# A change to a kernel

A Trainium2 kernel in raw Bass. Each change is traced through the code before it is run; then its result is given, and at the end why.

## The inputs

From the reference program:

~~~python
D_MODEL = 1024
BATCH = 1
SEQ = 1024
DEPTH = 2
GRID_W = 64
N_META = 16
EPS = 1e-6
ATTN_HEADS = 8
ATTN_KV_HEADS = 2
HEAD_DIM = 128
KV_REP = ATTN_HEADS // ATTN_KV_HEADS
ROPE_AXIS_DIM = HEAD_DIM // 2
ROPE_THETA = 10000.0
Q_BLOCK = 128
ATTN_WIDTH = ATTN_HEADS * HEAD_DIM
KV_WIDTH = ATTN_KV_HEADS * HEAD_DIM
S5_WIDTH = D_MODEL
S5_GROUP = 16
S5_GROUPS = S5_WIDTH // S5_GROUP
S5_STATE = 64
EVEN_IN_WIDTH = 2 * ATTN_WIDTH + 2 * KV_WIDTH + 2 * S5_WIDTH
EVEN_SPLITS = (ATTN_WIDTH, ATTN_WIDTH + KV_WIDTH, ATTN_WIDTH + 2 * KV_WIDTH,
               2 * ATTN_WIDTH + 2 * KV_WIDTH, 2 * ATTN_WIDTH + 2 * KV_WIDTH + S5_WIDTH)
MLSTM_WIDTH = 2 * D_MODEL
MLSTM_HEADS = 8
MLSTM_HEAD_V = MLSTM_WIDTH // MLSTM_HEADS
MLSTM_HEAD_QK = MLSTM_HEAD_V // 2
CONV_W = 5
CHUNK = 64
PAD_FRONT = CHUNK - N_META
NEG_BIG = -1e9
N_EVEN = (DEPTH + 1) // 2
N_ODD = DEPTH // 2
kernel_name = 'hybrid_attn_s5_mlstm_encoder'
~~~

The reference program's inputs, by name, type and shape:

~~~text
x: float32 [1, 1024, 1024]
meta_tokens: float32 [16, 1024]
norm_pre: float32 [2, 1024]
norm_post: float32 [2, 1024]
w_in_even: float32 [1, 1024, 4608]
q_norm: float32 [1, 128]
k_norm: float32 [1, 128]
ssm_a_re: float32 [1, 2, 64, 64]
ssm_a_im: float32 [1, 2, 64, 64]
ssm_log_dt: float32 [1, 2, 64]
ssm_b_re: float32 [1, 2, 64, 64, 16]
ssm_b_im: float32 [1, 2, 64, 64, 16]
ssm_c_re: float32 [1, 2, 64, 16, 64]
ssm_c_im: float32 [1, 2, 64, 16, 64]
ssm_d: float32 [1, 1024]
w_glu: float32 [1, 1024, 1024]
b_glu: float32 [1, 1024]
w_out_even: float32 [1, 2048, 1024]
w_in_odd: float32 [1, 1024, 4096]
conv_w: float32 [1, 5, 2048]
conv_b: float32 [1, 2048]
w_q: float32 [1, 8, 256, 128]
w_k: float32 [1, 8, 256, 128]
w_v: float32 [1, 8, 256, 256]
w_igate: float32 [1, 2, 2048, 8]
b_igate: float32 [1, 2, 8]
w_fgate: float32 [1, 2, 2048, 8]
b_fgate: float32 [1, 2, 8]
w_ogate: float32 [1, 2048, 2048]
b_ogate: float32 [1, 2048]
head_norm: float32 [1, 2048]
mlstm_skip: float32 [1, 2048]
w_out_odd: float32 [1, 2048, 1024]
~~~

## The kernel

This version passes the check below. Parts that the changes do not touch are left out, as marked.

~~~python
from contextlib import ExitStack, contextmanager
import math
import numpy as np
import concourse.bass as bass
from concourse import mybir
D = 1024
L = 1040
META = 16
P = 128
KC = D // P
HEADS, KV, HD = 8, 2, 128
G, GP, NS = 64, 16, 64
# ... lines 13 to 16 left out
MH, MV, MK = 8, 256, 128
CONV = 5
GRID_W = 64
EPS = 1e-6
# ... lines 21 to 27 left out
PIECES = [(0, 264), (264, 512), (776, 264)]
# ... lines 29 to 41 left out
class Signal:
    def __init__(self, sem, per=1, credit=0):
        self.sem, self.per, self.credit = sem, per, credit
    def start(self, eng):
        eng.sem_inc(self.sem, self.credit)
    def wait(self, eng, i, k):
        eng.wait_ge(self.sem, i * self.per + (k + self.credit))
class Steps:
    def __init__(self, eng, sem):
        self.eng, self.sem, self.n, self.base = eng, sem, 0, 0
# ... lines 52 to 56 left out
    def free(self, instruction):
        instruction.then_inc(self.sem, 1)
        self.n += 1
        return instruction
    @contextmanager
    def loop(self, count, per):
        before = self.n
# ... lines 64 to 68 left out
def trunk(nc, a, out):
    outer = ExitStack()
    Stage.finished = []
    with outer:
        top = Stage(nc, outer)
# ... lines 74 to 76 left out
        d = dict(
# ... lines 78 to 80 left out
            sz=dram("sz", 2 * KC, P, L), cz=dram("cz", 2 * KC, P, L), qk=dram("qk", MH, 2, P, L),
# ... lines 82 to 99 left out
        sz_stored, cz_stored = ([low.sem(f"{n}_stored{b}") for b in range(2)] for n in ("sz", "cz"))
# ... lines 101 to 127 left out
        with ExitStack() as with_h:
            sh = Stage(nc, with_h)
            h = [sh.sb(n, [P, KC, L], F32R) for n in ("h_hi", "h_lo")]
            units, count = odd_units()
# ... lines 132 to 150 left out
class Stage:
    count = 0
# ... lines 153 to 155 left out
    def sb(self, name, shape, dtype=F32):
        Stage.count += 1
        return self.stack.enter_context(self.nc.sbuf_tensor(f"{name}_{Stage.count}", shape, dtype))
    def ps(self, name, columns):
        Stage.count += 1
        return self.stack.enter_context(self.nc.psum_tensor(f"{name}_{Stage.count}", [P, columns], F32))
    def sem(self, name):
        Stage.count += 1
        self.sems.append(self.nc.alloc_semaphore(f"{name}_{Stage.count}"))
        return self.sems[-1]
# ... lines 166 to 168 left out
def stage(nc):
    with ExitStack() as stack:
        s = Stage(nc, stack)
        yield s
        Stage.finished += s.sems
        if len(Stage.finished) > 100:
            nc.clear_and_free_semaphores(Stage.finished)
            nc.all_engine_barrier()
            Stage.finished = []
def rows_of(region):
    return region[:, PO:PO + L]
# ... lines 180 to 220 stand in the diff
    def __init__(self, nc, s, units, raw, loaded, tiles=None):
        assert units % 2 == 0
        self.nc, self.units = nc, units
        self.tiles = tiles or (KC,) * units
        self.raw, self.loaded = raw, loaded
# ... lines 226 to 229 left out
    def load(self, sp, i, u, source):
        self.split.wait(sp, i, 2 * (u - 1))
        half = self.tiles[u] // 2
        for part in range(2):
            tiles = slice(part * half, (part + 1) * half)
            sp.dma_start(self.raw[:, u % 2, tiles, :], source[:, tiles, :]).then_inc(self.loaded[u % 2][part], 16)
    def split_all(self, gp, turns, ones):
        self.split.start(gp)
        do = Steps(gp, self.steps)
        with do.loop(turns, 2 * self.units) as i:
            for u in range(self.units):
                b, half = u % 2, self.tiles[u] // 2
                for part in range(2):
                    gp.wait_ge(self.loaded[b][part], i * (8 * self.units) + 16 * (u // 2 + 1))
# ... lines 244 to 269 left out
    ROWS.append((sum(n for _, n in ROWS), _m))
# ... lines 271 to 273 left out
def load_rows(sp, a, dst, off, m, sem):
    if off < META:
        sp.dma_start(dst[0:META - off, :], a["meta_tokens"][off:META, :]).then_inc(sem, 16)
        sp.dma_start(dst[META - off:m, :], a["x"][0:off + m - META, :]).then_inc(sem, 16)
        return 32
    sp.dma_start(dst[0:m, :], a["x"][off - META:off - META + m, :]).then_inc(sem, 16)
    return 16
def project_rows(nc, a, d, c, w_out, cat, layer, tiles, given, stored, out=None, h=None, then=None, then_sums=None):
    HK, SL, HQ = KC, 3, 2
    NQ = HK // HQ
    NTL = len(tiles)
# ... lines 285 to 288 left out
    NORMS = 2 if more else 1
    with stage(nc) as s:
# ... lines 291 to 294 left out
        part = early = s.sb("part", [P, 2, D])
# ... lines 296 to 298 left out
        stat = s.sb("stat", [P, NTL, NORMS, 3])
# ... lines 300 to 313 left out
        made = s.sem("rows_made")
        scaled, turned = s.sem("rows_scaled"), s.sem("rows_turned")
# ... lines 316 to 323 left out
        with nc.Block() as block:
            @block.sync
            def _(sp):
# ... lines 327 to 337 left out
                for sem, count in given["ready"][0]:
                    sp.wait_ge(sem, count)
# ... lines 340 to 356 left out
                for sem, count in given["ready"][1]:
                    sp.wait_ge(sem, count)
# ... lines 359 to 383 left out
                    sp.dma_start(early[0:m, b, :], d["part"][t, 0:m, :]).then_inc(tile_loaded[b], 16)
# ... lines 385 to 390 left out
                for t, (off, m) in enumerate(tiles):
                    sp.wait_ge(made, t + 1)
                    dst = d["res"][off:off + m, :] if more else out[off - META:off - META + m, :]
# ... lines 394 to 400 left out
            def _(gp):
                for at in range(2 * HK):
                    if at == HK // 2:
                        for sem, count in given["ready"][1]:
                            gp.wait_ge(sem, count)
                    gp.wait_ge(wh_done, at + 1)
                    for n in range(2):
                        cols = slice(n * 512, n * 512 + 512)
                        nc.gpsimd.tensor_tensor(w[1][:, at % HK, cols], wr[:, at % 2, cols],
                                                w[0][:, at % HK, cols].bitcast(F32), ALU.subtract).then_inc(wl_done, 1)
                if then:
                    for u in range(2):
                        for half in range(2):
                            then.split_half(gp, u, half, c["ones"])
# ... lines 415 to 605 left out
    at = 2 * G * GP
# ... lines 607 to 619 left out
def load_given(eng, a, given):
    loaded = given["loaded"]
    for r in range(2):
        rows = slice(r * NS, (r + 1) * NS)
        for q, part in enumerate(("re", "im")):
# ... lines 625 to 632 left out
        for q, part in enumerate(("re", "im")):
# ... lines 634 to 637 left out
def complex_table(eng, do, out, tmp, pw, x, sign, groups=GB):
# ... lines 639 to 649 left out
def s5_states(nc, c, d, t, gates_stored):
    with stage(nc) as s:
# ... lines 652 to 657 left out
        loaded = [s.sem(f"u_loaded{b}") for b in range(2)]
        tab_loaded = [s.sem(f"table_half{half}_loaded") for half in range(2)]
        built = s.flag("table_built")
        turned = s.flag("turned", per=4, credit=8)
# ... lines 662 to 668 left out
            def _(sp):
                for n in range(G // GB):
                    if n < EARLY:
                        if n:
                            for half in range(2):
                                sp.wait_ge(tab_loaded[half], 16 * n)
                        if n >= 2:
                            sp.wait_ge(turned.sem, turned.per * (n - 1) + turned.credit)
                        for half in range(2):
                            g = slice(half * GB // 2, (half + 1) * GB // 2)
                            sp.dma_start(table[:, n % 2, :, g].rearrange("p q g s f -> p q (g s f)"),
                                         d["tab_in"][n][:, :, half, :]).then_inc(tab_loaded[half], 16)
                    if n >= 2:
                        sp.wait_ge(loaded[n % 2], 16 * (n // 2))
                    g = slice(n * GB, (n + 1) * GB)
                    sp.dma_start(us[:, g, :], uv[:, g, :]).then_inc(loaded[n % 2], 16)
            @block.vector
            def _(dve):
                do = Steps(dve, steps)
                do.free(nc.vector.memset(t["Z"][:, 0, :, :], 0.0))
                with do.loop((G // GB - EARLY) // 2, 12) as i:
                    for b in range(2):
                        n = i * 2 + b + EARLY
                        turned.wait(dve, n, -4)
                        g = bass.ds(n * GB, GB)
                        do(complex_table(nc.vector, do, table[:, b], tmp,
                                         t["pw_in"][:, :, :, g].rearrange("p s q g -> p q s g"),
                                         t["B"][:, :, g, :], 1))
                        dve.sem_inc(built.sem, 1)
# ... lines 698 to 727 left out
            def _(act):
                copied.start(act)
                stored.start(act)
                for b in range(2):
                    act.wait_ge(gates_stored[b], 16 * HEADS)
                with act.Fori(0, G // GB // 2) as i:
                    for b in range(2):
                        nb = i * 2 + b
                        for m in range(4):
                            turned.wait(act, nb, m + 1)
                            summed.wait(act, nb, 2 * m + 2 - GB)
                            nc.scalar.activation(wl[:, 2 * m:2 * m + 2, :, :].rearrange("p g q m -> p (g q m)"),
                                                 tp[m % 2][:, :], ACT.Copy).then_inc(copied.sem, 1)
                        for g in range(GB):
                            summed.wait(act, nb, g + 1)
                            gg = bass.ds(nb * GB + g, 1)
                            nc.scalar.activation(
                                t["Z"][:, 1:CH + 1, :, gg].rearrange("p c q g -> p q (c g)"),
                                zp[g % 4][:, 0:2 * CH].rearrange("p (q c) -> p q c", q=2),
                                ACT.Copy).then_inc(stored.sem, 1)
def s5_scan(nc, gp, t, tmp, steps, turns):
    do = Steps(gp, steps)
# ... lines 750 to 765 left out
def s5_outputs(nc, a, c, d, t, vt, given, heads_stored):
    BACK = (T - 1) * GP
    K = 2 * BACK + GP
    HALF = GB // 2
    NB = G // GB
    with stage(nc) as s:
# ... lines 772 to 793 left out
        with nc.Block() as block:
# ... lines 795 to 845 left out
            def _(dve):
# ... lines 847 to 860 left out
                def lags(n):
                    for m in range(2):
# ... lines 863 to 865 left out
                        dst = kt[32 * (n % 2):32 * (n % 2) + GP, m * HALF:(m + 1) * HALF, :]
# ... lines 867 to 937 left out
            def _(gp):
                rows = slice(NS, P)
                gp.wait_ge(set_apart, 2)
                for b in range(2):
                    gp.wait_ge(heads_stored[b], 16 * HEADS)
                for n in range(NB):
                    if n >= 2:
                        gp.wait_ge(done, (n - 1) * GB)
                    for q in range(2):
                        ins = nc.gpsimd.tensor_copy(
                            rhs[rows, n % 2, :, q, ::-1],
                            t["Z"][rows, 0:CH, q, n * GB:(n + 1) * GB].rearrange("p c g -> p g c"))
                    ins.then_inc(gathered[1], 1)
            @block.scalar
            def _(act):
                def evict(n):
                    b = n % 2
                    if n >= 2:
                        act.wait_ge(y_stored[b], 16 * (n // 2))
                    for m in range(GB):
                        at = n * GB + m
                        act.wait_ge(done, at + 1)
                        nc.scalar.activation(ys[:, b, m, :], yp[at % 4][:, 0:CH],
                                             ACT.Gelu_apprx_tanh).then_inc(y_copied, 1)
                    act.wait_ge(y_copied, (n + 1) * GB)
                    act.dma_start(yv[:, n * GB:(n + 1) * GB, :], ys[:, b, :, :]).then_inc(y_stored[b], 16)
                act.wait_ge(lag_copied, 2)
                for j in range(1, T, 2):
                    off = (T - 1 - j) * GP
                    act.dma_start(toe[j * GP:(j + 1) * GP, 0, :, :], kt[0:GP, :, off:off + P]).then_inc(windowed[0], 16)
                for n in range(NB):
                    evict(n)
SCALE = HD ** -0.5
class UnitWeights:
    def __init__(self, nc, s, tiles, buffers=2):
# ... lines 973 to 975 left out
        self.loaded = [[s.sem(f"w_loaded{b}{part}") for part in range(2)] for b in range(2)]
        self.split, self.hi_done = s.sem("w_split"), s.sem("w_hi_done")
        self.piece_done = s.sem("piece_done")
    def load(self, sp, u, source):
        half = self.tiles[u] // 2
        for part in range(2):
# ... lines 982 to 984 left out
            sp.dma_start(self.raw[:, u % 2, tiles, :], source[:, tiles, :]).then_inc(self.loaded[u % 2][part], 16)
    def split_half(self, gp, u, part, ones):
        half = self.tiles[u] // 2
        gp.wait_ge(self.loaded[u % 2][part], 16 * (u // 2 + 1))
        if part == 0 and u >= self.buffers:
            gp.wait_ge(self.piece_done, len(PIECES) * (u - self.buffers + 1))
# ... lines 991 to 997 left out
        kc, (off, n) = self.tiles[u], PIECES[j]
# ... lines 999 to 1007 left out
GATE_PARTS = [(0, 4, 0), (4, 8, 1), (8, 9, 0)]
# ... lines 1009 to 1016 left out
def front(nc, a, c, d, h, t, kr, vt, g_stored):
    NB, NTL, NP = 3, len(ROWS), len(PIECES)
    HALF = HD // 4
# ... lines 1020 to 1039 left out
    with stage(nc) as s:
# ... lines 1041 to 1051 left out
        flat_st = st[:, :, :, :].rearrange("p b s c -> p (b s c)")
        tabs = flat_st[:, 0:2 * HG * T * GP], more[:, :]
        ttmp = flat_st[:, 2 * HG * T * GP:4 * HG * T * GP].rearrange("p (q g s f) -> p q g s f", q=2, g=HG, s=T)
        stat = s.sb("stat", [P, NTL, 3])
# ... lines 1056 to 1066 left out
        pt = more[:, 0:8 * G].rearrange("p (q e g) -> p q e g", q=2, e=4)
        a0 = more[:, 8 * G:10 * G].rearrange("p (q g) -> p q g", q=2)
        reg = [s.ps(f"r{b}", 1536) for b in range(2)]
        bank = s.ps("bank0", 512), s.ps("bank1", 512)
        loaded = [s.sem(f"rows_loaded{b}") for b in range(NB)]
        gain_loaded = s.sem("gain_loaded")
        squared, rooted = s.sem("squares_summed"), s.sem("root_done")
        scaled, turned = s.sem("rows_scaled"), s.sem("rows_turned")
# ... lines 1075 to 1079 left out
        read = s.sem("piece_read")
        u_copied, u_stored = s.sem("u_copied"), [s.sem(f"u_stored{b}") for b in range(2)]
        gained, squares, swapped = s.sem("gained"), s.sem("q_squared"), s.sem("swapped")
        ss, root, normed = s.sem("squares_added"), s.sem("q_root_done"), s.sem("normed")
# ... lines 1084 to 1089 stand in the diff
        uv = d["u"].rearrange("s p g c -> g p s c")
        def reads(u, p):
            if u < 2:
                return read, made_at(u, p)
            if u in gate_at:
                return gated, NP * gate_at[u] + p + 1
            return read, NP * copies.index(u) + p + 1
        with nc.Block() as block:
            @block.sync
            def _(sp):
                def load_w(u):
                    kind, n = units[u]
                    col = base[kind] + n * P
                    weights.load(sp, u, win[:, :, col:col + P])
                def load_rows_of(n):
                    if n >= NB:
                        sp.wait_ge(scaled, n - NB + 1)
                    load_rows(sp, a, xt[:, n % NB, :], *ROWS[n], loaded[n % NB])
# ... lines 1108 to 1144 left out
            def _(gp):
                for u in range(len(units)):
                    for part in range(2):
                        if u == weights.buffers and part == 0:
                            gp.wait_ge(weights.piece_done, 2 * NP)
                        weights.split_half(gp, u, part, c["ones"])
            @block.tensor
            def _(pe):
                def turn(n):
                    m = ROWS[n][1]
                    pe.wait_ge(scaled, n + 1)
                    for k in range(KC):
# ... lines 1157 to 1161 left out
                        if k % 4 == 3:
                            ins.then_inc(turned, 1)
# ... lines 1164 to 1170 left out
                def add_squares(r, p):
# ... lines 1172 to 1184 left out
                    nc.tensor.matmul(bank[p % 2][:, 0:m], c["ones"][:, :], sq[:, off:off + m],
                                     start=True, stop=True).then_inc(ss, 1)
                def turn_values(n, part):
                    t0, t1, b = GATE_PARTS[part]
# ... lines 1189 to 1193 left out
                    for i in range(t0, t1):
                        off, m = KEYS[i]
                        last = nc.tensor.transpose(bank[b][0:m, (i - t0) * P:(i - t0 + 1) * P], vf[:, off:off + m],
                                                   c["ident"][:, :])
                    last.then_inc(v_turned, 1)
                def turn_c(n):
# ... lines 1200 to 1202 left out
                    else:
                        pe.wait_ge(c_copied, n)
                    for kk in range(4):
# ... lines 1206 to 1211 stand in the diff
                        step(*one)
                for n, one in enumerate(rest):
                    if n == 6:
                        pe.wait_ge(params, GIVEN_LOADS)
                        pe.wait_ge(lo_done, 2 * NTL)
                        for q in range(2):
                            nc.tensor.transpose(bank[0][:, q * G:(q + 1) * G], a_in[:, q, :], c["ident"][0:G, 0:G])
                        nc.tensor.transpose(bank[0][:, 2 * G:3 * G], d_rows[:, :, :].rearrange("g s p -> g (s p)"),
                                            c["ident"][0:G, 0:G]).then_inc(a_turned, 1)
# ... lines 1221 to 1232 left out
            def _(act):
                def split_h(n):
                    off, m = ROWS[n]
                    for b in range(2):
                        act.wait_ge(turned, 2 * n + b + 1)
# ... lines 1238 to 1240 left out
                def piece(u, p):
# ... lines 1242 to 1246 left out
                    if kind == "u":
                        if p == 0 and u >= 2:
                            act.wait_ge(u_stored[b], 16 * GB * (u // 2))
                        nc.scalar.activation(st[:, b, :, off // T:(off + m) // T].rearrange("p s c -> p c s"),
                                             src.rearrange("p (c s) -> p c s", s=T), ACT.Copy).then_inc(read, 1)
# ... lines 1252 to 1255 left out
                    elif kind in "kq":
# ... lines 1257 to 1262 left out
                        nc.scalar.activation(qg[:, off:off + m], src, ACT.Copy,
                                             scale=c["col"](kind + "_norm", 0)).then_inc(gained, 1)
# ... lines 1265 to 1267 left out
                        act.sem_inc(read, 1)
                    elif kind == "v":
# ... lines 1270 to 1275 left out
                        act.sem_inc(read, 1)
# ... lines 1277 to 1281 left out
                def roots(r, p):
# ... lines 1283 to 1286 left out
                    nc.scalar.activation(rs[:, off:off + m], bank[p % 2][:, 0:m], ACT.Sqrt, bias=c["eps"][:, :],
                                         scale=1.0 / HD).then_inc(root, 1)
                def values_out(n, part):
                    t0, t1, b = GATE_PARTS[part]
                    m = KEYS[t1 - 1][1]
                    act.wait_ge(v_turned, 3 * n + part + 1)
                    nc.scalar.activation(vt[0:m, t0:t1, n, 0:HD],
                                         bank[b][0:m, 0:(t1 - t0) * P].rearrange("p (t f) -> p t f", f=P),
                                         ACT.Copy).then_inc(v_out, 1)
                def finish(u):
# ... lines 1297 to 1302 left out
                        else:
                            act.dma_start(d["q"][n], resn).then_inc(n_stored, 16)
                    if u in gate_at:
                        g = gate_at[u]
# ... lines 1307 to 1312 stand in the diff
                        act.wait_ge(loaded[n % NB], sum(16 * (2 if ROWS[i][0] < META else 1)
                                                        for i in range(n % NB, n + 1, NB)))
                        nc.scalar.activation(sqr[0:m, :], xt[0:m, n % NB, :], ACT.Square,
                                             accum_out=stat[0:m, n, 0:1]).then_inc(squared, 1)
                        act.wait_ge(squared, n + 1)
                        nc.scalar.activation(stat[0:m, n, 1:2], stat[0:m, n, 0:1], ACT.Sqrt, bias=c["eps"][0:m, :],
# ... lines 1319 to 1324 stand in the diff
                    act.wait_ge(asked, 1 if n == 0 else 2)
                    nc.scalar.activation(x[:, dst, :], x[:, src, :], f, scale=scale).then_inc(answered, 1)
                for p in range(1, NP):
                    for u in range(2):
# ... lines 1329 to 1347 left out
            def _(dve):
                v = nc.vector
                do = Steps(dve, steps)
                def lower(n):
                    off, m = ROWS[n]
                    for b in range(2):
                        dve.wait_ge(hi_done, 2 * n + b + 1)
                        v.tensor_tensor(h[1][:, 4 * b:4 * b + 4, off:off + m],
# ... lines 1356 to 1361 stand in the diff
                        m = ROWS[n][1]
                        dve.wait_ge(rooted, n + 1)
                        do(v.reciprocal(stat[0:m, n, 2:3], stat[0:m, n, 1:2]))
                        if n >= 2:
                            dve.wait_ge(turned, 2 * n - 2)
                        v.scalar_tensor_tensor(y[0:m, n % 2, :], xt[0:m, n % NB, :], stat[0:m, n, 2:3], gain[0:m, :],
# ... lines 1368 to 1380 left out
                two(X(1), X(1), ROUND, ALU.add)
# ... lines 1382 to 1386 left out
                dve.sem_inc(asked, 1)
# ... lines 1388 to 1403 left out
                dve.sem_inc(asked, 1)
# ... lines 1405 to 1465 left out
                dve.sem_inc(tables_done, 1)
# ... lines 1467 to 1473 left out
                def normalise(u):
# ... lines 1475 to 1489 left out
                    dve.sem_inc(normed, 1)
                def gate(u):
                    g = gate_at[u]
                    for p, (off, m) in enumerate(PIECES):
                        dve.wait_ge(sig, NP * g + p + 1)
                        dst = resg[g % 2][:, off:off + m]
                        do(v.tensor_tensor(dst, dst, reg[u % 2][:, 512 * p:512 * p + m], ALU.mult))
                        dve.sem_inc(gated, 1)
                def build(n):
# ... lines 1499 to 1509 left out
                    dve.sem_inc(tabled, 1)
# ... lines 1511 to 1519 left out
def heads(nc, c, d, kr, vt, t, gates_stored, stored):
    REP = HEADS // KV
    NU, NB = 2 * HEADS, 3
    HEAD = [i + g * REP for i in range(REP) for g in range(KV)]
    WIDE = max(w for _, w, _, _ in PARTS)
# ... lines 1525 to 1531 left out
        at = (n + 2) * NT + (NT * (i + 1) - 1) // PARTS[n % 2][2]
# ... lines 1533 to 1542 left out
    with stage(nc) as s:
        qf = s.sb("q", [P, L])
        q = s.sb("q_hi", [P, L], F32R), s.sb("q_lo", [P, L], F32R)
        sb = s.sb("prob", [P, NB, NT, WIDE])
        top, peak = s.sb("top", [P, WIDE]), s.sb("peak", [P, 5])
# ... lines 1548 to 1550 left out
        reg = ([s.ps(f"long{b}", 1024) for b in range(2)], [s.ps(f"short{b}", 512) for b in range(2)])
# ... lines 1552 to 1596 left out
            def _(gp):
                s5_scan(nc, gp, t, scan_tmp, scan_steps, scan_turns)
# ... lines 1599 to 1798 left out
def s5_glu(nc, a, c, d, given, heads_stored, stored):
    with stage(nc) as s:
# ... lines 1801 to 1806 left out
        reg = [s.ps(f"r{b}", 1536) for b in range(2)]
# ... lines 1808 to 1816 left out
            def _(sp):
                for j in range(KC - 2, KC):
                    sp.wait_ge(given["y_stored"][j % 2], 16 * (KC // 2))
                    load_turned(sp, d, j, late[:, j % 2, :], yl[j])
                for i in range(KC // 2):
                    for b in range(2):
                        if i:
                            weights.load(sp, i, b, glu[:, :, i * 256 + b * P:i * 256 + (b + 1) * P])
                        gated.wait(sp, i, b - 1)
                        sp.dma_start(gate[:, b, :], d["gb"][i * 2 + b]).then_inc(gl[b], 16)
                weights.split.wait(sp, KC // 2, 0)
                w_out = a["w_out_even"].rearrange("(k p) n -> k p n", p=P)
                cat = d["cat"].rearrange("k p t -> p k t")
                for b in range(2):
                    sp.dma_start(given["w"][:, b, :], w_out[b]).then_inc(given["w_loaded"][b], 16)
                for b in range(2):
                    sp.wait_ge(heads_stored[b], 16 * HEADS)
                for q in range(4):
                    k = slice(q * KC // 4, (q + 1) * KC // 4)
                    sp.dma_start(given["x"][q], cat[:, k, 0:FIRST_COLS]).then_inc(given["x_loaded"][q], 16)
            @block.gpsimd
            def _(gp):
                weights.split_all(gp, KC // 2, c["ones"])
            @block.tensor
            def _(pe):
                weights.used.start(pe)
                def rows(k):
                    pe.wait_ge(lod, k + 1)
                    return yr[0][:, k, :], yr[1][:, k, :]
                with pe.Fori(0, KC // 2) as i:
                    for b in range(2):
                        sig.wait(pe, i, b - 1)
                        weights.product(pe, i, b, reg[b], rows)
            @block.scalar
            def _(act):
                sig.start(act)
                for b in range(2):
                    stored[b].start(act)
                for j in range(KC):
                    act.wait_ge(yl[j], 16 * GB)
                    nc.scalar.activation(yr[0][:, j, :], yin[j], ACT.Copy).then_inc(hid, 1)
                with act.Fori(0, KC // 2) as i:
                    for b in range(2):
                        weights.used.wait(act, i, b + 1)
                        gated.wait(act, i, b - 1)
                        nc.scalar.activation(sg[:, b, :], rows_of(reg[b]), ACT.Sigmoid,
                                             bias=c["cols_a"][:, bass.ds(i * 2 + (c["b_glu"] + b), 1)]
                                             ).then_inc(sig.sem, 1)
                    for b in range(2):
                        gated.wait(act, i, b + 1)
                        act.dma_start(d["cat"][i * 2 + (KC + b)], out[:, b, :]).then_inc(stored[b].sem, 16)
            @block.vector
            def _(dve):
                gated.start(dve)
                do = Steps(dve, steps)
                for j in range(KC):
                    dve.wait_ge(hid, j + 1)
                    nc.vector.tensor_tensor(yr[1][:, j, :], yin[j], yr[0][:, j, :].bitcast(F32),
                                            ALU.subtract).then_inc(lod, 1)
                for i in range(KC // 2):
                    for b in range(2):
                        dve.wait_ge(gl[b], i * 16 + 16)
                        stored[b].wait(dve, i, 0)
                        do(nc.vector.tensor_tensor(both[:, b, :].rearrange("p (s c) -> p s c", s=T),
                                                   gate[:, b, :].rearrange("p (c s) -> p s c", s=T),
                                                   yin[2 * i + b].rearrange("p (s c) -> p s c", s=T), ALU.mult))
                        sig.wait(dve, i, b + 1)
                        nc.vector.tensor_tensor(out[:, b, :].rearrange("p (c s) -> p s c", s=T),
                                                both[:, b, :].rearrange("p (s c) -> p s c", s=T),
                                                sg[:, b, :].rearrange("p (s c) -> p s c", s=T),
                                                ALU.mult).then_inc(gated.sem, 1)
def odd_units():
# ... lines 1889 to 1894 left out
    count = len(units)
# ... lines 1896 to 1898 left out
def conv_gates(nc, a, c, d, h, weights, listed, count, raw, sz0, sums, kt_stored, res_stored):
    EDGE = CONV // 2
    N = NT - 1
    F, B = slice(0, MH), slice(32, 40)
    units = listed[0:count]
    at = {unit: u for u, unit in enumerate(units)}
    with stage(nc) as s:
# ... lines 1906 to 1909 left out
        xc = s.sb("xc", [P, 2, 2, L])
# ... lines 1911 to 1933 left out
        NP = len(PIECES)
        with nc.Block() as block:
            @block.sync
            def _(sp):
                for u, (kind, i, b) in enumerate(listed[0:count + 2]):
                    if kind in "qk":
                        weights.load(sp, u, wqv[kind][i])
                    elif u >= 2:
                        col = i * 256 + b * P + (W2 if kind == "z" else 0)
# ... lines 1943 to 1957 left out
            def _(gp):
                for u in range(2, count + 2):
                    for part in range(2):
                        weights.split_half(gp, u, part, c["ones"])
            @block.tensor
            def _(pe):
# ... lines 1964 to 1986 left out
                def turn_keys(i, part):
                    t0, t1, bank = GATE_PARTS[part]
# ... lines 1989 to 2024 left out
            def _(act):
# ... lines 2026 to 2034 left out
                def piece(u, j):
# ... lines 2036 to 2039 left out
                    if kind == "x":
# ... lines 2041 to 2043 left out
                        dst = xm[:, i % 2, b, EDGE + off:EDGE + off + n]
# ... lines 2045 to 2110 left out
            def _(dve):
# ... lines 2112 to 2125 left out
                def tap(i, n, b):
                    col = n * 2 * KC + 2 * i + b
# ... lines 2128 to 2133 left out
                    do(v.tensor_scalar(acc[:, b, :], x[:, 0:L], tap(i, 0, b), c["col"]("conv_b", 2 * i + b),
                                       ALU.mult, ALU.add))
# ... lines 2136 to 2198 left out
def mlstm_z(nc, a, c, d, h, weights, units, first, hs, raw, sz0, kt_stored, sz_stored, cz_stored):
# ... lines 2200 to 2202 left out
    N = NT - 1
    VW = MV + 1
    NP = len(PIECES)
    SLOTS = 2 * NT - 1
# ... lines 2207 to 2209 left out
    with stage(nc) as s:
        sz = [sz0] + [s.sb(f"sz{n}", [P, 2, L]) for n in range(1, 4)]
# ... lines 2212 to 2232 left out
        hp = s.ps("h", 2048)
# ... lines 2234 to 2246 left out
        root_done, scaled, turned = s.sem("root_done"), s.sem("h_scaled"), s.sem("h_turned")
        tanh_done, z_read = s.sem("tanh_done"), s.sem("z_read")
        cz_done, tails_done = s.sem("cz_done"), s.sem("tails_done")
# ... lines 2250 to 2276 left out
        with nc.Block() as block:
            @block.sync
            def _(sp):
                def load_w(u):
                    if u < ZS:
                        _, i, b = units[u]
                        col = W2 + i * 256 + b * P
# ... lines 2284 to 2358 left out
            def _(pe):
# ... lines 2360 to 2409 left out
                def turn(j, n):
                    pe.wait_ge(scaled, 3 * j + n + 1)
                    for t in GROUPS[n]:
                        m = TILES[t][1]
                        for f in range(2):
                            if t < N:
                                dst = hp[:, f * 1024 + t * P:f * 1024 + (t + 1) * P]
                            else:
                                dst = kq[:, f * m:(f + 1) * m]
                            last = nc.tensor.transpose(dst, hs[0:m, t, f * P:(f + 1) * P], c["ident"][0:m, 0:m])
# ... lines 2420 to 2564 left out
            def _(gp):
                def masked(j, t):
# ... lines 2567 to 2571 left out
                    nc.gpsimd.tensor_tensor(D_[0:m, g % 2, :, 0:m], bmb[0:m, :, off:off + m], masks[0:m, :, 0:m],
                                            ALU.add).then_inc(dm_done, 1)
# ... lines 2574 to 2599 left out
            def _(dve):
                v = nc.vector
                do = Steps(dve, steps)
                def take_z(u, p):
                    _, i, b = units[u]
                    off, n = PIECES[p]
                    dst = sz[i % 4][:, b, off:off + n]
                    dve.wait_ge(tanh_done, NP * u + p + 1)
                    v.scalar_tensor_tensor(dst, dst, 1.0, zb[(NP * u + p) % 2][:, 0:n],
                                           ALU.add, ALU.mult).then_inc(z_read, 1)
                def add(j, n, dst, src, t, r):
# ... lines 2611 to 2616 left out
                    dve.sem_inc(u_added, 1)
                def denominators(g):
# ... lines 2619 to 2628 left out
                    dve.sem_inc(den_done, 1)
                def both_halves(g):
# ... lines 2631 to 2633 left out
                    v.scalar_tensor_tensor(hs[0:m, t, :], bank(g, 1)[0:m, 0:MV], rd[0:m, 1:2], hf[0:m, :],
                                           ALU.mult, ALU.add).then_inc(hs_done, 1)
# ... lines 2636 to 2644 left out
                def gate_tails(j):
                    m = TILES[N][1]
                    dve.wait_ge(turned, 3 * j + 3)
                    dve.wait_ge(sz_stored[j % 2], 16 * (j // 2 + 1))
                    for f in range(2):
                        dst = sz[j % 4][:, f, N * P:L]
                        v.scalar_tensor_tensor(dst, kq[:, f * m:(f + 1) * m], c["col"]("head_norm", 2 * j + f), dst,
                                               ALU.mult, ALU.mult).then_inc(tails_done, 1)
                def gate(j, f):
                    feature = 2 * j + f
# ... lines 2655 to 2660 stand in the diff
                                    ALU.subtract).then_inc(x_lo, 1)
                early = [(u, p) for u in range(Z_FIRST) for p in range(NP)]
                taken = iter(early)
                do.free(v.memset(ssq[:, :], 0.0))
                do(v.memset(v1[0][:, :, MV:VW], 1.0))
                dve.sem_inc(ones_set, 1)
                for x in (bn, m_n, ln):
                    do.free(v.memset(x, 0.0))
                do.free(v.memset(end[:, :, :], 0.0))
# ... lines 2670 to 2674 left out
                do.free(v.tensor_tensor_scan(e1, keep, lf, 0.0, ALU.mult, ALU.add))
                do(v.tensor_tensor_scan(mn, lf, li, 0.0, ALU.add, ALU.max))
                take_z(*next(taken))
                take_z(*next(taken))
                for dst, src in ((bn, e1), (m_n, mn), (ln, li)):
                    do.free(v.tensor_copy(dst[F, :], src[F, :]))
                    do(v.tensor_copy(dst[B, :], src[B, ::-1]))
# ... lines 2682 to 2697 left out
                dve.sem_inc(asked, 1)
                take_z(*next(taken))
                dve.wait_ge(answered, 1)
                dve.sem_inc(rows_ready, 1)
# ... lines 2702 to 2712 left out
                for j in range(MH + 1):
                    for k in range(SLOTS if j < MH else N):
# ... lines 2715 to 2717 left out
                        if j < MH and k < N:
                            add(j, k, cb[:, N - 1 - k, :], None if k == 0 else cb[:, N - k, :], N - k, 1)
                        if t >= 0:
# ... lines 2721 to 2727 left out
                            if t < N:
                                add(j, k, cf[:, (t + 1) % 2, :], None if t == 0 else cf[:, t % 2, :], t, 0)
# ... lines 2730 to 2734 left out
                        if t >= 1:
                            both_halves(NT * j + t - 1)
                        if j and k == 0:
# ... lines 2738 to 2743 stand in the diff
                        if j and k == 7:
                            gate(j - 1, 1)
                        if j == MH - 1 and 1 <= k <= KC:
                            low(k - 1)
def ogate(nc, a, c, d, h, weights, first, sz0, given, sz_stored, cz_stored, stored):
    NP, NO, SLOTS = len(PIECES), 2 * KC, 8
    order = [(2, 0), (3, 0), (2, 1), (3, 1), (0, 1), (1, 1)] + [(o, half) for o in range(4, NO) for half in range(2)]
    seq = [2, 3, 0, 1] + list(range(4, NO))
    at = {unit: first + u for u, unit in enumerate(order)}
    with stage(nc) as s:
        x = [s.sb(n, [P, KC, L], F32R) for n in ("xc_hi", "xc_lo")]
        buf = s.sb("buffer", [P, SLOTS, L])
        og, cz, xc, sz = (buf[:, 2 * n:2 * n + 2, :] for n in range(4))
        reg = [s.ps(f"r{b}", 1536) for b in range(2)]
        xl = [s.sem(f"x_loaded{b}") for b in range(SLOTS)]
        x_hi, x_lo = s.sem("x_hi_done"), s.sem("x_lo_done")
        read, added = s.sem("piece_read"), s.sem("halves_added")
        taken = [s.sem(f"gated_loaded{b}") for b in range(2)]
        made = s.sem("hh_made")
        steps = s.sem("dve_steps")
        wog = a["w_ogate"].rearrange("(h k p) n -> h p k n", p=P, k=KC)
        with nc.Block() as block:
            @block.sync
            def _(sp):
                def operands(n):
                    o = seq[n]
                    sp.wait_ge(x_lo, KC)
                    if n >= 2:
                        sp.wait_ge(made, n - 1)
# ... lines 2773 to 2776 left out
                    for dst, src in ((cz, "cz"), (xc, "xc"), (sz, "sz")):
                        sp.dma_start(dst[:, o % 2, :], d[src][o]).then_inc(taken[o % 2], 16)
# ... lines 2779 to 2785 left out
                sp.wait_ge(made, 4)
# ... lines 2787 to 2793 left out
            def _(gp):
                for u in range(1, len(order)):
                    for part in range(2):
                        weights.split_half(gp, first + u, part, c["ones"])
            @block.tensor
            def _(pe):
                for o, half in order:
                    n = seq.index(o)
                    for p in range(NP):
                        if n >= 2 and (half == 0 or o < 2):
                            pe.wait_ge(read, NP * (n - 2) + p + 1)
                        for k in range(KC):
                            if (o, half) == (2, 1):
                                pe.wait_ge(x_lo, k + 1)
                            weights.step(pe, at[o, half], p, k, reg[o % 2][:, 512 * p:512 * p + 512],
                                         pair(x if half else h), first=(half == 0 or o < 2), last=(half == 1))
            @block.scalar
            def _(act):
                for k in range(KC):
                    act.dma_start(buf[:, k, :], d["xc"][KC + k]).then_inc(xl[k], 16)
# ... lines 2814 to 2819 left out
                for n, o in enumerate(seq):
                    for p, (off, m) in enumerate(PIECES):
# ... lines 2822 to 2829 left out
                        nc.scalar.activation(og[:, o % 2, off:off + m], src,
                                             ACT.Sigmoid, bias=c["col"]("b_ogate", o)).then_inc(read, 1)
                    act.wait_ge(made, n + 1)
                    act.dma_start(d["hh"][o], og[:, o % 2, :]).then_inc(stored[o % 2], 16)
            @block.vector
            def _(dve):
                v = nc.vector
                do = Steps(dve, steps)
                for k in range(KC):
                    dve.wait_ge(x_hi, k + 1)
                    v.tensor_tensor(x[1][:, k, :], buf[:, k, :], x[0][:, k, :].bitcast(F32),
                                    ALU.subtract).then_inc(x_lo, 1)
                for n, o in enumerate(seq):
                    b = o % 2
                    dve.wait_ge(taken[b], 48 * (n // 2 + 1))
                    do(v.scalar_tensor_tensor(xc[:, b, :], xc[:, b, :], c["col"]("mlstm_skip", o), sz[:, b, :],
                                              ALU.mult, ALU.mult))
                    if o < 2:
                        for p, (off, m) in enumerate(PIECES):
# ... lines 2849 to 2857 stand in the diff
    pos[0, META:] = np.repeat(np.arange(n // GRID_W, dtype=np.float32), GRID_W)
    pos[1, META:] = np.tile(np.arange(GRID_W, dtype=np.float32), n // GRID_W)
    axis = HD // 2
    freqs = (np.float32(10000.0) ** (-np.arange(0, axis, 2, dtype=np.float32) / np.float32(axis))).astype(np.float32)
# ... lines 2862 to 2865 left out
    half = HD // 4
# ... lines 2867 to 2873 left out
def scan_starts():
    keep = np.ones((40, L), np.float32)
# ... lines 2876 to 2906 left out
~~~

## The check

Each version is built for the chip and then run in the instruction-level simulator with its race detector on. The run must end, and the outputs must be finite and agree with the reference within bounds. A version can fail by a data race, a semaphore race, a deadlock, NaN or inf, wrong values, a read of memory that it has not written, or a refusal by the build. The simulator fills memory that was never written with NaN and refuses most reads of bytes that still belong to an earlier tile.

## Change 1, to the kernel above

~~~diff
--- before.py
+++ after.py
@@ -180,41 +180,24 @@
 COLS_A = [("q_norm", 1), ("k_norm", 1), ("b_glu", 8),
           ("conv_b", 16), ("b_ogate", 16), ("head_norm", 16), ("mlstm_skip", 16)]
 def constants(nc, top, a, c):
-    NA = sum(n for _, n in COLS_A)
     c["ident"] = top.sb("ident", [P, P])
     c["ones"] = top.sb("ones", [P, P])
     c["cols_a"] = top.sb("cols_a", [P, 112])
     c["conv_w"] = top.sb("conv_w", [P, CONV * 2 * KC])
     c["eps"] = top.sb("eps", [P, 1])
-    with stage(nc) as s:
-        ra, rb = s.sb("ra", [P, P]), s.sb("rb", [P, P])
-        pt = s.ps("pt", 512)
-        loaded, turned = s.sem("params_loaded"), s.sem("turned")
-        with nc.Block() as block:
-            @block.sync
-            def _(sp):
-                sp.dma_start(c["ident"][:, :], a["ident"]).then_inc(loaded, 16)
-                at = 0
-                for name, n in COLS_A:
-                    c[name] = at
-                    sp.dma_start(ra[at:at + n, :], a[name].rearrange("(r p) -> r p", p=P)).then_inc(loaded, 16)
-                    at += n
-                sp.dma_start(rb[0:CONV * 16, :], a["conv_w"].rearrange("w (r p) -> (w r) p", p=P)).then_inc(loaded, 16)
-            @block.vector
-            def _(dve):
-                nc.vector.memset(c["ones"][:, :], 1.0)
-                nc.vector.memset(c["eps"][:, :], EPS)
-                dve.wait_ge(turned, 1)
-                half = c["head_norm"]
-                nc.vector.tensor_copy(c["cols_a"][:, 0:half], pt[:, 0:half])
-                nc.vector.tensor_scalar(c["cols_a"][:, half:NA], pt[:, half:NA], 0.5, None, ALU.mult)
-                nc.vector.tensor_copy(c["conv_w"][:, :], pt[:, 128:128 + CONV * 16])
-            @block.tensor
-            def _(pe):
-                pe.wait_ge(loaded, 16 * (len(COLS_A) + 2))
-                nc.tensor.transpose(pt[:, 0:NA], ra[0:NA, :], c["ident"][0:NA, 0:NA])
-                nc.tensor.transpose(pt[:, 128:128 + CONV * 16], rb[0:CONV * 16, :],
-                                    c["ident"][0:CONV * 16, 0:CONV * 16]).then_inc(turned, 1)
+    c["ident_loaded"] = top.sem("ident_loaded")
+    at = 0
+    for name, n in COLS_A:
+        c[name] = at
+        at += n
+    with nc.Block() as block:
+        @block.sync
+        def _(sp):
+            sp.dma_start(c["ident"][:, :], a["ident"]).then_inc(c["ident_loaded"], 16)
+        @block.vector
+        def _(dve):
+            nc.vector.memset(c["ones"][:, :], 1.0)
+            nc.vector.memset(c["eps"][:, :], EPS)
     a_cols = c["cols_a"]
     c["col"] = lambda name, i: a_cols[:, c[name] + i:c[name] + i + 1]
 class Weights:
@@ -1084,6 +1067,10 @@
         k_hi, n_stored = s.sem("k_hi"), s.sem("q_stored")
         v_copied, v_turned, v_out = s.sem("v_copied"), s.sem("v_turned"), s.sem("v_out")
         sig, gated = s.sem("sigmoid_done"), s.sem("gated")
+        table_asked = s.sem("root_table_asked")
+        cols_loaded, cols_turned, cols_made = s.sem("cols_loaded"), s.sem("cols_turned"), s.sem("cols_made")
+        NA = sum(n for _, n in COLS_A)
+        ra, rb = flat_st[:, 0:P], flat_st[:, P:2 * P]
         tabled, tab_stored = s.sem("table_built"), [s.sem(f"table_stored{b}") for b in range(2)]
         steps = s.sem("dve_steps")
         win = a["w_in_even"].rearrange("(k p) n -> p k n", p=P)
@@ -1206,6 +1193,12 @@
                         last = nc.tensor.transpose(bank[1][:, kk * P:(kk + 1) * P], c_in[:, q, 4 * k + kk, :],
                                                    c["ident"][:, :])
                     last.then_inc(c_turned, 1)
+                pe.wait_ge(c["ident_loaded"], 16)
+                pe.wait_ge(cols_loaded, 16 * (len(COLS_A) + 1))
+                nc.tensor.transpose(reg[1][:, 0:NA], ra[0:NA, :], c["ident"][0:NA, 0:NA])
+                nc.tensor.transpose(reg[1][:, P:P + CONV * 16], rb[0:CONV * 16, :],
+                                    c["ident"][0:CONV * 16, 0:CONV * 16]).then_inc(cols_turned, 1)
+                pe.wait_ge(cols_made, 1)
                 for n in range(NTL):
                     turn(n)
                     for one in early.get(n, ()):
@@ -1307,6 +1300,11 @@
                         kind, n = units[u]
                         act.wait_ge(gated, NP * (g + 1))
                         act.dma_start(d["g" + kind][n], resg[g % 2]).then_inc(g_stored[g % 2], 16)
+                nc.scalar.activation(stat[:, 0, 1:2], c["eps"][:, :], ACT.Sqrt).then_inc(table_asked, 1)
+                for name, n in COLS_A:
+                    act.dma_start(ra[c[name]:c[name] + n, :], a[name].rearrange("(r p) -> r p", p=P)).then_inc(cols_loaded, 16)
+                act.dma_start(rb[0:CONV * 16, :], a["conv_w"].rearrange("w (r p) -> (w r) p", p=P)).then_inc(cols_loaded, 16)
+                act.wait_ge(table_asked, 1)
                 for n in range(NTL + 1):
                     if n < NTL:
                         m = ROWS[n][1]
@@ -1319,6 +1317,7 @@
                                              scale=1.0 / D).then_inc(rooted, 1)
                     if n:
                         split_h(n - 1)
+                act.wait_ge(cols_made, 1)
                 for u in range(2):
                     piece(u, 0)
                 for n, (f, src, dst, scale) in enumerate(calls):
@@ -1356,6 +1355,12 @@
                                         bank[b][:, 0:4 * m].rearrange("p (k t) -> p k t", k=4),
                                         h[0][:, 4 * b:4 * b + 4, off:off + m].bitcast(F32),
                                         ALU.subtract).then_inc(lo_done, 1)
+                half = c["head_norm"]
+                dve.wait_ge(cols_turned, 1)
+                do.free(v.tensor_copy(c["cols_a"][:, 0:half], reg[1][:, 0:half]))
+                do.free(v.tensor_scalar(c["cols_a"][:, half:NA], reg[1][:, half:NA], 0.5, None, ALU.mult))
+                do(v.tensor_copy(c["conv_w"][:, :], reg[1][:, P:P + CONV * 16]))
+                dve.sem_inc(cols_made, 1)
                 dve.wait_ge(gain_loaded, 16)
                 for n in range(NTL + 1):
                     if n < NTL:
@@ -2655,6 +2660,17 @@
                     col, dst = c["col"]("head_norm", feature), sz[j % 4][:, f, :]
                     v.scalar_tensor_tensor(dst[:, 0:N * P], hp[:, f * 1024:(f + 1) * 1024], col, dst[:, 0:N * P],
                                            ALU.mult, ALU.mult).then_inc(cz_done, 1)
+                def gate_group(j, n):
+                    dve.wait_ge(turned, 3 * j + n + 1)
+                    if n == 2:
+                        gate_tails(j)
+                    t0, t1 = 4 * (n - 1), 4 * n
+                    for f in range(2):
+                        dst = sz[j % 4][:, f, t0 * P:t1 * P]
+                        last = v.scalar_tensor_tensor(dst, hp[:, f * 1024 + t0 * P:f * 1024 + t1 * P],
+                                                      c["col"]("head_norm", 2 * j + f), dst, ALU.mult, ALU.mult)
+                        if n == 2:
+                            last.then_inc(cz_done, 1)
                 def low(k):
                     dve.wait_ge(x_hi, k + 1)
                     v.tensor_tensor(h[1][:, k, :], sz[1][:, k % 2, :], h[0][:, k, :].bitcast(F32),
@@ -2738,6 +2754,9 @@
                             both_halves(NT * j - 1)
                         if j and 2 <= k < 5:
                             scale(j - 1, k - 2)
+                        if j == MH and 5 <= k < 7:
+                            gate_group(j - 1, k - 4)
+                            continue
                         if j and k == 6:
                             gate_tails(j - 1)
                             gate(j - 1, 0)
@@ -2849,9 +2868,14 @@
                             dve.wait_ge(weights.piece_done, NP * at[o, 1] + p + 1)
                             part = sz0[:, o, off:off + m]
                             v.tensor_tensor(part, part, reg[b][:, 512 * p:512 * p + m], ALU.add).then_inc(added, 1)
-                    dve.wait_ge(read, NP * (n + 1))
-                    do(v.tensor_tensor(og[:, b, :], og[:, b, :], cz[:, b, :], ALU.mult))
-                    v.tensor_tensor(og[:, b, :], og[:, b, :], xc[:, b, :], ALU.add).then_inc(made, 1)
+                    for off, m, count in ((0, L, NP),) if n < NO - 1 else [(*PIECES[p], p + 1) for p in range(NP)]:
+                        part = slice(off, off + m)
+                        dve.wait_ge(read, NP * n + count)
+                        do(v.tensor_tensor(og[:, b, part], og[:, b, part], cz[:, b, part], ALU.mult))
+                        last = v.tensor_tensor(og[:, b, part], og[:, b, part], xc[:, b, part], ALU.add)
+                        if count < NP:
+                            do(last)
+                    last.then_inc(made, 1)
 def rope_tables():
     n = L - META
     pos = np.zeros((2, L), np.float32)
~~~

### Trace

1. The diff, in order.
   - `constants`: drops the stage with `ra`, `rb`, `pt` and the transposes; adds `c["ident_loaded"]`.
   - `front`, declarations: five semaphores; `ra`, `rb` become the first 256 columns of `flat_st`.
   - `front`, PE: two waits, two transposes into `reg[1]`, and a wait on `cols_made`.
   - `front`, ACT: a dummy Sqrt into `stat[:, 0, 1:2]`, eight DMAs, and a wait on `cols_made` before `piece`.
   - `front`, DVE: three evictions into `cols_a` and `conv_w`, then `cols_made`.
   - `mlstm_z`, DVE: `gate_group(j, n)`, called at `j == MH`, `k` in 5 and 6, followed by `continue`.
   - `ogate`, DVE: the last output is made in three pieces.

2. Does `ident` still arrive before a read? The removed block took away `pe.wait_ge(loaded, 16 * 9)`. In `front`, PE now executes `pe.wait_ge(c["ident_loaded"], 16)` ahead of its transposes. One DMA feeds that semaphore, and 16 is its full count. It belongs to `top`, whose list is not added to `Stage.finished` in the printed lines. The ordering is present.

3. Are the parameter rows complete? `NA` = 1+1+8+16+16+16+16 = 74. ACT issues seven DMAs plus one for `rb`, so `cols_loaded` reaches 128. PE waits for 16 * (7+1) = 128, the full total, so early partial increments cannot satisfy it. `ra[0:74]` and `rb[0:80]` are written in full over 128 columns. The outputs are columns 0:74 and 128:208 of one 2 KiB bank. The second transpose may clear accumulation bits but not data, as the Trainium skill's PSUM page states.

4. Can `flat_st` or `reg[1]` be reused too early? DVE waits `cols_turned` 1, evicts, and raises `cols_made` after the `do`. PE waits `cols_made` before `turn(0)` and the early steps. ACT waits for it before `piece(0, 0)`, which writes `st` and may use the columns. The definition of `sqr` is left out, so an alias there cannot be judged. Shown accesses are ordered. The cycle PE to DVE to PE is acyclic: transposes precede the PE wait.

5. Does the dummy Sqrt collide? It writes `stat[:, 0, 1:2]` and increments `table_asked`; ACT waits for 1 before its row loop. DVE reads `stat` only after `rooted`. `eps` was made in the preceding Block. The body of Block's exit is not printed, but the old last copies into `conv_w` also carried no increment. That hand-over stays as it was.

6. `ogate`: for n = 0..14 the inner loop has one entry, (0, 1040, 3), giving `read >= 3n+3` and one `made`. For n = 15 it has (0,264), (264,512), (776,264), with waits 46, 47 and 48. ACT produces exactly those piece increments. The first two adds pass through `do`; only the third carries `made`, which becomes 16. Each piece touches its own columns. The count and the ranges agree.

7. `mlstm_z`: how many trips has the last round? `GATE_PARTS` ends at tile 9, `PIECES` ends at 776+264 = 1040, and nine 128-row tiles give `NT` = 9. Thus `N` = 8. `dst[:, 0:N * P]` beside a 1024-column slice of `hp` confirms it. With `MH` = 8, the line `range(SLOTS if j < MH else N)` gives k = 0..7 at j = 8.

8. Round j = 8 by hand.
   - k = 5: `gate_group(7, 1)` waits `turned >= 23` and multiplies `sz[3][:, f, 0:512]` in place for both f, with no `cz_done`.
   - k = 6: `gate_group(7, 2)` waits `turned >= 24`, calls `gate_tails(7)`, then multiplies columns 512:1024, with one `cz_done` for each f. The `continue` avoids the old tails and `gate(7, 0)`.
   - k = 7: the new condition is false. The unchanged `if j and k == 7: gate(j - 1, 1)` runs `gate(7, 1)`.

9. Who orders the k = 5 write against the earlier store of `sz[3]`? The old path called `gate_tails(7)` first, and it has `dve.wait_ge(sz_stored[j % 2], 16 * (j // 2 + 1))`: `sz_stored[1] >= 64`. `gate` itself has no wait. The corresponding wait for j = 5 covered only 48. `gate_group(7, 1)` waits for `turned` alone, then overwrites `sz[3]`. The wait for 64 comes a slot later, inside `gate_group(7, 2)`. `turned` is raised by PE transposes of `hs`, and nothing printed ties it to the store DMA that reads `sz[3]` into `d["sz"]`. That leaves a DMA read and a DVE write of the same 512 columns unordered. The Trainium skill's DMA page makes the full completion semaphore the available ordering, and that wait is missing here.

10. What does k = 7 do? Through round 7, `cz_done` received 2 for each of seven j, 14 in all. `gate_group(7, 2)` lifts it to 16. The last feature is then already complete and its store may start, since two increments for each j is the old schedule. `gate(7, 1)` then writes `sz[3][:, 1, 0:1024]` again, multiplying by `hp` and `head_norm` a second time, and raises 17. This write is again unordered with the store into `d["cz"]`, whose lines are left out. If it lands first, the feature is also wrong.

11. Could a hidden line skip k = 7? The three lines after the `for` are not shown. The old kernel needed `gate(7, 1)` at exactly j = 8, k = 7 for feature 15, and the diff does not alter those lines. The trip therefore occurs.

12. Weighing: the `front` and `ogate` changes are ordered in their printed accesses. `mlstm_z` holds two faults. The in-place write at k = 5 ahead of `sz_stored` is met first; the repeated gate at k = 7 then overwrites a tile already released by `cz_done`. Both touch SBUF that a DMA may be reading. The race detector is expected to report before values are compared; wrong numbers from the double product are the second possibility.

Verdict before the run: it fails with a data race (chance of passing: 4 in 100).

### Result

The version failed with a data race.

~~~text
RaceCondition: Single-core race (core 0)
READ(sz3_310) without proper synchronization with prior op WRITE(sz3_310) which is DVE instruction #1968, but this READ is only synchronized with DVE instructions through #1966.
Prior Instruction I-23956 : DVE TensorScalarPtr out=[dt.float32@sz3_310_set+1040:[[2080, 128], [1, 512]]] in=[dt.float32@h_336_set+1024:[[2048, 128], [1, 512]], dt.float32@cols_a_3_set+57:[[112, 128], [1, 1]], dt.float32@sz3_310_set+1040:[[2080, 128], [1, 512]]] op0=AluOpType.mult reverse0=False op1=AluOpType.mult reverse1=False apply_transpose=False is_tensor_scalar_addr=False is_scalar_tensor_tensor=True is_tensor_tensor_scan=False negate_second_output=False 
Current Instruction I-23964 : DVE TensorScalarPtr out=[dt.float32@sz3_310_set+1040:[[2080, 128], [1, 1024]]] in=[dt.float32@h_336_set+1024:[[2048, 128], [1, 1024]], dt.float32@cols_a_3_set+57:[[112, 128], [1, 1]], dt.float32@sz3_310_set+1040:[[2080, 128], [1, 1024]]] op0=AluOpType.mult reverse0=False op1=AluOpType.mult reverse1=False apply_transpose=False is_tensor_scalar_addr=False is_scalar_tensor_tensor=True is_tensor_tensor_scan=False negate_second_output=False  update:S[cz_done_373]++1
~~~

## Trying a fix

Step 10: I-23964, `gate(7, 1)`, reads all 1024 columns from offset 1040 of `sz3_310`, including the 512 of I-23956, `gate_group(7, 1)`: write #1968, ordered only through #1966. The last round must skip that gate; step 9's missing `sz_stored` wait is added before the early write.

~~~diff
--- before.py
+++ after.py
@@ -2663,4 +2663,5 @@
                 def gate_group(j, n):
                     dve.wait_ge(turned, 3 * j + n + 1)
+                    dve.wait_ge(sz_stored[j % 2], 16 * (j // 2 + 1))
                     if n == 2:
                         gate_tails(j)
@@ -2761,5 +2762,5 @@
                             gate_tails(j - 1)
                             gate(j - 1, 0)
-                        if j and k == 7:
+                        if 0 < j < MH and k == 7:
                             gate(j - 1, 1)
                         if j == MH - 1 and 1 <= k <= KC:
~~~

Round 8 now multiplies every column of feature 15 once, and `cz_done` ends at 16 as in the old schedule. The added wait asks for 64, the count `gate_tails(7)` already needs one slot later, so a deadlock is unlikely. The left-out `GROUPS` must put tiles 0 to 3 within the first two groups; otherwise `hp` is read too early. The `ogate` pieces follow this fault and have not yet been exercised, though their printed counts agree. Chance of passing: 88 in 100.

The patched version passed the check.

The pass confirms that the guard on `gate(7, 1)` cures the reported fault; the patched version was not run on a chip. The added `sz_stored` wait follows step 9 and rests on left-out store lines. The failing run passed the k = 5 write without a report, so the wait is more order than any run called for.

## Why change 1 failed

Rule, from the message: a DVE read of a DVE write needs synchronisation even on one queue. The Trainium skill's VectorE page also says that the pipeline drain does not make this safe. Before the change each feature passed through `gate` once, so no later gate reread its product.

On a chip the stale read is unlikely, since other DVE operations lie between. The second multiplication is real, and would likely leave wrong or mixed values (not run; the store's wait is left out).

The trace in hindsight. Partly a wrong cause. Steps 8, 10 and 11 found the stray `gate(7, 1)`, but step 10 paired it with the store DMA; the message pairs it with the k = 5 DVE write. Step 9, "that wait is missing here", and step 12, "is met first", rested on left-out lines: the failing run went past that write and reported only the later read. The pass of the patched version, which has the wait, does not show that it was needed. Step 1, "five semaphores", is false: the `front` declarations add four. Step 7, "nine 128-row tiles", is false: eight have 128 rows and the ninth has 16, though `NT` = 9 holds. The pass reports nothing against the `front` and `ogate` changes.

To carry over. When a special last round replaces per-slot work with grouped work, run every remaining slot of that round and check that each old call whose work the group replaces is skipped; also check whether a write is read again on the same engine with no wait on its completion in between, whether or not it carries an increment.
